# A change to a kernel

A Trainium2 kernel in raw Bass. Each change is traced through the code before it is run; then its result is given, and at the end why.

## The inputs

From the reference program:

~~~python
D_MODEL = 1024
BATCH = 1
SEQ = 256
DEPTH = 2
N_A_LAYERS = DEPTH // 2
N_B_LAYERS = DEPTH - N_A_LAYERS
N_DENSE_LAYERS = (DEPTH + 1) // 2
N_MOE_LAYERS = DEPTH // 2
SB_HEADS = 16
SB_HEAD_DIM = D_MODEL // SB_HEADS
MLA_HEADS = 16
Q_LORA_RANK = 384
KV_LORA_RANK = 256
QK_NOPE_DIM = 64
QK_ROPE_DIM = 32
V_HEAD_DIM = 64
ROPE_THETA = 10000.0
D_FF_DENSE = 2816
N_EXPERTS = 8
TOP_K = 2
D_FF_EXPERT = 3584
Q_BLOCK = 128
EXPERT_BLOCK = 128
EPS = 1e-6
kernel_name = "yoco_stickbreak_mla_moe_trunk"
_drawn_inputs = setup_inputs
def setup_inputs(seed: int = 0) -> dict:
    key = jax.random.key(seed)
    ks = iter(jax.random.split(key, 32))
    def w(shape, fan_in):
        return jax.random.normal(next(ks), shape, jnp.float32) * (fan_in ** -0.5)
    def g(shape):
        return 1.0 + 0.02 * jax.random.normal(next(ks), shape, jnp.float32)
    sb_w = SB_HEADS * SB_HEAD_DIM
    return {
        "x": jax.random.normal(next(ks), (BATCH, SEQ, D_MODEL), jnp.float32),
        "g_mix": g((DEPTH, D_MODEL)),
        "g_ffn": g((DEPTH, D_MODEL)),
        "sb_w_qkv": w((N_A_LAYERS, D_MODEL, 3 * sb_w), D_MODEL),
        "sb_w_o": w((N_A_LAYERS, sb_w, D_MODEL), sb_w),
        "kv_g_src": g((D_MODEL,)),
        "kv_w_a": w((D_MODEL, KV_LORA_RANK + QK_ROPE_DIM), D_MODEL),
        "kv_g_a": g((KV_LORA_RANK,)),
        "kv_w_b": w((KV_LORA_RANK, MLA_HEADS * (QK_NOPE_DIM + V_HEAD_DIM)), KV_LORA_RANK),
        "kv_g_k_nope": g((QK_NOPE_DIM,)),
        "kv_g_k_pe": g((QK_ROPE_DIM,)),
        "mla_w_q_a": w((N_B_LAYERS, D_MODEL, Q_LORA_RANK), D_MODEL),
        "mla_g_q_a": g((N_B_LAYERS, Q_LORA_RANK)),
        "mla_w_q_b": w((N_B_LAYERS, Q_LORA_RANK, MLA_HEADS * (QK_NOPE_DIM + QK_ROPE_DIM)), Q_LORA_RANK),
        "mla_g_q_nope": g((N_B_LAYERS, QK_NOPE_DIM)),
        "mla_g_q_pe": g((N_B_LAYERS, QK_ROPE_DIM)),
        "mla_w_o": w((N_B_LAYERS, MLA_HEADS * V_HEAD_DIM, D_MODEL), MLA_HEADS * V_HEAD_DIM),
        "ffn_w_gate": w((N_DENSE_LAYERS, D_MODEL, D_FF_DENSE), D_MODEL),
        "ffn_w_up": w((N_DENSE_LAYERS, D_MODEL, D_FF_DENSE), D_MODEL),
        "ffn_w_down": w((N_DENSE_LAYERS, D_FF_DENSE, D_MODEL), D_FF_DENSE),
        "moe_w_router": w((N_MOE_LAYERS, D_MODEL, N_EXPERTS), D_MODEL),
        "moe_b_router": 0.01 * jax.random.normal(next(ks), (N_MOE_LAYERS, N_EXPERTS), jnp.float32),
        "moe_w_gate": w((N_MOE_LAYERS, N_EXPERTS, D_MODEL, D_FF_EXPERT), D_MODEL),
        "moe_w_up": w((N_MOE_LAYERS, N_EXPERTS, D_MODEL, D_FF_EXPERT), D_MODEL),
        "moe_w_down": w((N_MOE_LAYERS, N_EXPERTS, D_FF_EXPERT, D_MODEL), D_FF_EXPERT),
    }
def setup_inputs(seed=0):
    import zlib
    import numpy as np
    out = dict(_drawn_inputs(seed))
    spreads = {}
    factors = {'kv_g_src': 8.0,
     'kv_g_a': 6.13,
     'kv_g_k_nope': 8.0,
     'kv_g_k_pe': 8.0,
     'mla_g_q_a': 6.618,
     'mla_g_q_nope': 8.0,
     'mla_g_q_pe': 8.0,
     'moe_b_router': 101.207}
    for name, (base, spread) in spreads.items():
        noise = np.random.default_rng([zlib.crc32(name.encode()), seed]).standard_normal(out[name].shape)
        drawn = base * np.exp(spread * noise) if base else spread * noise
        out[name] = __import__('jax').numpy.asarray(drawn.astype(out[name].dtype))
    for name, factor in factors.items():
        out[name] = (out[name] * factor).astype(out[name].dtype)
    return out
~~~

## The kernel

This version passes the check below. Parts that the changes do not touch are left out, as marked.

~~~python
from contextlib import ExitStack
import concourse.bass as bass
from concourse import mybir
ALL = slice(None)
F32 = mybir.dt.float32
F32R = mybir.dt.float32r
I32 = mybir.dt.int32
U32 = mybir.dt.uint32
ALU = mybir.AluOpType
ACT = mybir.ActivationFunctionType
AXX = mybir.AxisListType.X
P = 128
D = 1024
S = 256
# ... lines 15 to 20 stand in the diff
QH = 4
KH = 8
RQ = 384
RKV = 256
FD = 2816
FT = FD // P
FE = 3584
NE = 8
CH = 512
NC = FE // CH
# ... lines 31 to 38 left out
G_MIX0, G_FFN0, G_KV, G_MIX1, G_FFN1, G_KVA, G_QA, G_KN, G_QN = 0, 8, 16, 24, 32, 40, 42, 45, 46
# ... lines 40 to 43 left out
def plan(w):
# ... lines 45 to 47 left out
    for c in range(6):
        for q in range(2):
            out.append(("qkv", (4, CH), rows(w["qkv"], 4 * q, 4, c * CH, c * CH + CH)))
    for q in range(4):
        out.append(("sbo", (2, D), rows(w["sbo"], 2 * q, 2, 0, D)))
    for c in range(5):
        for m in ("gate", "up"):
            for q in range(2):
                out.append((m, (4, CH), rows(w[m], 4 * q, 4, c * CH, c * CH + CH)))
    for q in range(2):
        out.append(("tail", (4, 2, 256), [rows(w[m], 4 * q, 4, 5 * CH, FD) for m in ("gate", "up")]))
# ... lines 59 to 78 left out
def build(nc, x_d, gains_d, gpe_d, rope_d, gffn1_d, wr_d, br_d, w, eg, eu, ed, out_d):
    pre = plan(w)
    NPRE = len(pre)
    first = {}
# ... lines 83 to 87 left out
    with ExitStack() as ctx:
        base = (nc.sbuf_base + 63) // 64 * 64
        end = nc.sbuf_usable_end
        at = [base]
        def put(name, shape, dt=F32, off=None):
# ... lines 93 to 100 left out
            return nc.alloc_sbuf_tensor_at(name, shape, dt, offset=o)
        def sem(name):
            return ctx.enter_context(nc.semaphore(name))
# ... lines 104 to 108 left out
        xTh = put("xTh", [P, KD, S], F32R)
        xTl = put("xTl", [P, KD, S], F32R)
        ident = put("ident", [P, P])
        ones = put("ones", [P, P])
        before = put("before", [P, P])
        ntri = put("ntri", [P, P])
        nones = put("nones", [P, P])
# ... lines 116 to 124 left out
        one = put("one", [P, 1])
# ... lines 126 to 134 left out
        def lay(*items):
            o, got = arena, []
            for name, shape, dt in items:
                got.append(put(name, shape, dt, off=o))
                n = 4
                for s in shape[1:]:
# ... lines 141 to 149 stand in the diff
            ("kf", [P, T, HEADS, QK], F32), ("q2", [P, T, HEADS, QK], F32), ("v2", [P, T, HEADS, HD], F32),
            ("kT2", [P, HEADS, S], F32), ("qT2", [P, HEADS, S], F32))
        o = arena + 4 * (2 * T * HEADS * QK + T * HEADS * HD + HEADS * S)
        kva, qa = put("kva", [P, T, RKV + ROPE], off=o), put("qa", [P, T, RQ], off=o + 2304)
        cTh, cTl = put("cTh", [P, 2, S], F32R, off=o + 5376), put("cTl", [P, 2, S], F32R, off=o + 7424)
        aTh, aTl = put("aTh", [P, 3, S], F32R, off=o + 9472), put("aTl", [P, 3, S], F32R, off=o + 12544)
        o = arena + 4 * (2 * T * HEADS * QK + T * HEADS * HD)
        x2h, x2l = put("x2h", [P, KD, S], F32R, off=o), put("x2l", [P, KD, S], F32R, off=o + 4 * KD * S)
        mask, pm, pt, nm, sm, rc = lay(
            ("mask", [P, 384], F32), ("pm", [P, 4, 384], F32), ("pt", [P, 4, 384], F32),
            ("nm", [P, HEADS, 2], F32), ("sm", [P, HEADS, 2], F32), ("rc", [P, HEADS, 2], F32))
        (gbc, iota, onehot, ST, xgh, xgl, sl, hb, hTh, hTl, ysb, lg, mv, mi, ix, is1, is2, msk, gte, pex, ged,
         posm, cnt, rank, sel, slot, gt, ef, junk, tab) = lay(
            ("gbc", [P, D], F32), ("iota", [P, P], F32), ("onehot", [P, T, P], F32), ("ST", [P, S], F32),
            ("xgh", [P, KD, P], F32R), ("xgl", [P, KD, P], F32R), ("sl", [P, 2, CH], F32), ("hb", [P, 2, CH], F32),
            ("hTh", [P, 2, CH], F32R), ("hTl", [P, 2, CH], F32R), ("ysb", [P, D], F32),
# ... lines 166 to 170 left out
        ps = ctx.enter_context(nc.psum_tensor("ps", [P, 8, CH], F32))
        raw_landed = [sem(f"raw_landed{i}") for i in range(RAW)]
        hi_ready, lo_ready, units_used = sem("hi_ready"), sem("lo_ready"), sem("units_used")
        router_in, consts_in, ones_set, consts_ready = sem("router_in"), sem("consts_in"), sem("ones_set"), sem("consts_ready")
        x_in = [sem(f"x_in{t}") for t in range(T)]
        dve_done, act_done, pool_done = sem("dve_done"), sem("act_done"), sem("pool_done")
        sumsq_ready, squares_ready, rms_ready, xs_ready = sem("sumsq_ready"), sem("squares_ready"), sem("rms_ready"), sem("xs_ready")
# ... lines 178 to 184 stand in the diff
        silu_ready, h_ready, fTh_ready, fT_ready = (sem("silu_ready"), sem("h_ready"),
                                                              sem("fTh_ready"), sem("fT_ready"))
        low_squares, low_scaled, lowT_raw, lowTh_ready, lowT_ready = (
            sem("low_squares"), sem("low_scaled"), sem("lowT_raw"), sem("lowTh_ready"), sem("lowT_ready"))
        rope_ready, kpe_ready, v_out = sem("rope_ready"), sem("kpe_ready"), sem("v_out")
        heads_squared, k_normed, q_scaled, q_normed = sem("heads_squared"), sem("k_normed"), sem("q_scaled"), sem("q_normed")
        kqT_raw, qT_out, kT_out = sem("kqT_raw"), sem("qT_out"), sem("kT_out")
        sc_ready, max_ready, p_exp, p_ready = sem("sc_ready"), sem("max_ready"), sem("p_exp"), sem("p_ready")
        pT_raw, pT_ready, mask_ready = sem("pT_raw"), sem("pT_ready"), sem("mask_ready")
        logits_ready, wr_ready, gap_ready, gexp_ready = sem("logits_ready"), sem("wr_ready"), sem("gap_ready"), sem("gexp_ready")
        msk_ready, pos_ready, route_ready, gbc_in, iota_ready = (
            sem("msk_ready"), sem("pos_ready"), sem("route_ready"), sem("gbc_in"), sem("iota_ready"))
        onehot_ready, xgh_ready, aux_filled, aux_read = sem("onehot_ready"), sem("xgh_ready"), sem("aux_filled"), sem("aux_read")
        esilu_ready, eh_ready, ehT_raw, ehTh_ready, ehT_ready = (
            sem("esilu_ready"), sem("eh_ready"), sem("ehT_raw"), sem("ehTh_ready"), sem("ehT_ready"))
        ysb_ready, out_done = sem("ysb_ready"), sem("out_done")
# ... lines 201 to 207 left out
        def halves(u, kind=None):
            dims = pre[u][1] if kind is None else ((2, D) if kind == "down" else (4, CH))
# ... lines 210 to 213 left out
        class Units:
            def __init__(self, one_unit):
                self.n, self.one_unit = 0, one_unit
            def until(self, n):
                while self.n < min(n, NPRE):
                    self.one_unit(self.n, self.n, unit_floats(self.n))
                    self.n += 1
        block = ctx.enter_context(nc.Block())
        @block.sync
        def _(sp):
            for t in range(T):
                sp.dma_start(x[:, t, :], x_d[t * P:(t + 1) * P, :]).then_inc(x_in[t], 16)
            for dst, src in ((gains[:], gains_d), (gpe[:], gpe_d), (rope[:], rope_d.rearrange("(t p) a r -> p t a r", p=P))):
                sp.dma_start(dst, src).then_inc(consts_in, 16)
            for u, (_, dims, src) in enumerate(pre):
                if u >= RAW:
                    sp.wait_ge(lo_ready, u - RAW + 1)
                dst = shape_unit(raw[u % RAW], size(dims), *dims)
                if isinstance(src, list):
                    for m, part in enumerate(src):
                        sp.dma_start(dst[:, :, m, :], part).then_inc(raw_landed[u % RAW], 16)
                else:
                    sp.dma_start(dst, src).then_inc(raw_landed[u % RAW], 16)
            def load_item(j, e):
                for i, (kind, c, q) in enumerate(item_units):
                    s = (NPRE + i) % RAW
                    sp.wait_ge(lo_ready, j * NI + (NPRE + i - RAW + 1))
# ... lines 241 to 252 left out
            sp.wait_ge(route_ready, 1)
# ... lines 254 to 258 left out
            sp.wait_ge(aux_read, over * FILLS + (NE * FILLS + 6))
            for t in range(T):
                sp.dma_start(out_d[t * P:(t + 1) * P, :], x[:, t, :]).then_inc(out_done, 16)
            sp.wait_ge(out_done, 16 * T)
# ... lines 263 to 268 left out
        def _(act):
            for dst, src in ((wr[:], wr_d.rearrange("(k p) e -> p k e", p=P)), (br[:], br_d.partition_broadcast(P))):
                act.dma_start(dst, src).then_inc(router_in, 16)
            def round_unit(u, n, floats, j=None):
# ... lines 273 to 277 left out
                act.activation(hi[n % HI][:, 0:floats], raw[n % RAW][:, 0:floats], ACT.Copy).then_inc(hi_ready, 1)
            units = Units(round_unit)
            def mean_squares(n):
                for t in range(T):
# ... lines 282 to 287 left out
                    act.activation(xs[:, t, :], x[:, t, :], ACT.Square, scale=D ** -0.5,
                                   accum_out=ss[:, t:t + 1]).then_inc(squares_ready, 1)
                    act.wait_ge(squares_ready, k + 1)
                    act.activation(rt[:, t:t + 1], ss[:, t:t + 1], ACT.Sqrt, bias=eps[:]).then_inc(norm_root, 1)
            def norm_transposed(n, g):
                dst = x2h if n == 3 else xTh
                for b in range(4):
                    if n != 3:
                        act.wait_ge(xT_raw, turned(n, b + 1))
                    else:
                        act.wait_ge(xT_ready, 4 * 2 + b + 1)
                    if n:
                        act.wait_ge(units_used, norm_after[n])
                    for k in (2 * b, 2 * b + 1):
                        got = act.activation(dst[:, k, :], ps[:, 4 + b, (k % 2) * S:(k % 2 + 1) * S], ACT.Copy,
                                             scale=gains[:, g + k:g + k + 1])
                    got.then_inc(xTh_ready, 1)
# ... lines 305 to 311 stand in the diff
                act.wait_ge(units_used, first["qkv"] + 2 * c + 2)
                b = 4 * (c % 2)
                if c < 4:
                    dst = (qT if c < 2 else kT)[:, 4 * (c % 2):4 * (c % 2) + 4, :]
# ... lines 316 to 344 stand in the diff
                last = first["gate"] + 4 * c + (3 if c < 5 else 1)
                units.until(last + 4)
                act.wait_ge(units_used, last + 1)
                if c:
                    act.wait_ge(h_ready, c)
                b = 4 * (c % 2)
                act.activation(sg[:, 0:nt, :], ps[:, b:b + nt, 0:S], ACT.Silu).then_inc(silu_ready, 1)
                act.wait_ge(h_ready, c + 1)
# ... lines 353 to 360 stand in the diff
                for bank, cols, col, place in parts:
                    n = cols.stop - cols.start
                    act.activation(sq[:, place:place + n], ps[:, bank, cols], ACT.Square, scale=n ** -0.5,
                                   accum_out=ss[:, col:col + 1]).then_inc(low_squares, 1)
                act.wait_ge(low_squares, done + len(parts))
                a, b = parts[0][2], parts[-1][2] + 1
                act.activation(rt[:, a:b], ss[:, a:b], ACT.Sqrt, bias=eps[:]).then_inc(rms_ready, 1)
            def low_hi(k_tiles, dst, g, bank, n):
                act.wait_ge(lowT_raw, n)
                for k in range(k_tiles):
                    got = act.activation(dst[:, k, :], ps[:, bank + k // 2, (k % 2) * S:(k % 2 + 1) * S], ACT.Copy,
                                         scale=gains[:, g + k:g + k + 1])
# ... lines 373 to 375 left out
            def heads_root(i, parts):
                act.wait_ge(sumsq_ready, i + 1)
                for a, b, dim in parts:
                    got = act.activation(hr[:, i, a:b], hs[:, i, a:b], ACT.Sqrt, bias=eps[:], scale=1.0 / dim)
                got.then_inc(rms_ready, 1)
            units.until(first["kva"] + 4)
            act.wait_ge(units_used, first["kva"] + 2)
            low_roots(0, [(0, slice(0, RKV), 2, 0), (1, slice(0, RKV), 3, RKV),
                          (0, slice(RKV, RKV + ROPE), 4, 2 * RKV), (1, slice(RKV, RKV + ROPE), 5, 2 * RKV + ROPE)])
            units.until(first["kva"] + 5)
            low_hi(2, cTh, G_KVA, 0, 1)
            units.until(first["qa"] + 4)
            act.wait_ge(units_used, first["qa"] + 2)
            low_roots(4, [(2, slice(0, RQ), 6, D), (3, slice(0, RQ), 7, D + RQ)])
            units.until(first["qa"] + 5)
            low_hi(3, aTh, G_QA, 2, 2)
            for q in range(2):
# ... lines 393 to 395 left out
                heads_square(q, heads[:, :, :, 0:HD], 4 * 4 * HD)
                for n in range(2):
                    hh = slice(KH * q + 4 * n, KH * q + 4 * n + 4)
                    got = act.activation(v2[:, :, hh, :], heads[:, 2 * n:2 * n + 2, :, HD:2 * HD], ACT.Copy)
                got.then_inc(v_out, 1)
                heads_root(q, [(0, 16, HD)])
                units.until(first["kvb"] + q + 4)
            def k_out(g):
                act.wait_ge(kqT_raw, g + 1)
                act.activation(kT2[0:QK, 2 * g:2 * g + 2, :], ps[0:QK, g % 4, :].rearrange("p (h s) -> p h s", h=2),
                               ACT.Copy, scale=gains[0:QK, G_KN:G_KN + 1]).then_inc(kT_out, 1)
# ... lines 407 to 421 left out
            def pt_part(h):
                act.wait_ge(pT_raw, h + 1)
                act.activation(pt[:, h % 4, :], ps[:, 6 + h % 2, 0:384], ACT.Copy).then_inc(pT_ready, 1)
# ... lines 425 to 436 left out
            act.activation(pex[:], ged[:, :, 0], ACT.Exp).then_inc(gexp_ready, 1)
            act.wait_ge(route_ready, 1)
            items = act.value_load(tab[0:1, 0:1], min_val=NE, max_val=ITEMS)
            def gather_hi(half, fill, n, j):
                act.wait_ge(aux_filled, fill)
                if n is not None:
                    act.wait_ge(units_used, n)
                act.activation(xgh[:, 4 * half:4 * half + 4, :], ps[:, 7, :].rearrange("p (k s) -> p k s", s=P),
                               ACT.Copy).then_inc(xgh_ready, 1)
            def take_y(n):
                act.wait_ge(units_used, n)
                act.activation(ysb[:], ps[:, 4:6, :].rearrange("p b n -> p (b n)"), ACT.Copy).then_inc(ysb_ready, 1)
            for half in range(2):
                gather_hi(half, half + 1, None, None)
            with act.Fori(0, items) as j:
                done = [0]
# ... lines 453 to 456 left out
                def h_hi(c):
                    act.wait_ge(ehT_raw, j * NC + (c + 1))
                    act.activation(hTh[:, c % 2, :], ps[:, 6, :], ACT.Copy).then_inc(ehTh_ready, 1)
# ... lines 460 to 475 left out
        def _(dve):
            steps = [0]
            def after(ins):
                steps[0] += 1
                ins.then_inc(dve_done, 1)
                dve.wait_ge(dve_done, steps[0])
# ... lines 482 to 485 left out
            units = Units(subtract_unit)
            def normalise(n):
                for t in range(T):
                    dve.wait_ge(norm_root, T * (n - (n > 2)) + t + 1)
                    after(dve.reciprocal(rs[:, t:t + 1], rt[:, t:t + 1]))
                    dve.tensor_scalar(xs[:, t, :], x[:, t, :], rs[:, t:t + 1], None, ALU.mult).then_inc(xs_ready, 1)
            def norm_transposed(n, g):
                h, l = (x2h, x2l) if n == 3 else (xTh, xTl)
                for b in range(4):
                    dve.wait_ge(xTh_ready, 4 * n + b + 1)
                    for k in (2 * b, 2 * b + 1):
                        got = dve.scalar_tensor_tensor(
                            out=l[:, k, :], in0=ps[:, 4 + b, (k % 2) * S:(k % 2 + 1) * S], scalar=gains[:, g + k:g + k + 1],
                            in1=h[:, k, :].bitcast(F32), op0=ALU.mult, op1=ALU.subtract)
                    got.then_inc(xT_ready, 1)
            def add_projection(n, name, count):
                for t in range(T):
                    if t == 0:
                        dve.wait_ge(row0_ready, n + 1)
                    else:
                        dve.wait_ge(units_used, first[name] + count)
# ... lines 507 to 513 stand in the diff
                units.until(2 * c + 5)
            dve.wait_ge(router_in, 16 * 2)
# ... lines 516 to 538 stand in the diff
                last = first["gate"] + 4 * c + (3 if c < 5 else 1)
                units.until(last + 4)
                dve.wait_ge(silu_ready, c + 1)
                if c:
                    dve.wait_ge(fT_ready, c)
                b = 4 * (c % 2)
                dve.tensor_tensor(hm[:, 0:nt, :], sg[:, 0:nt, :], ps[:, b:b + nt, S:2 * S], ALU.mult).then_inc(h_ready, 1)
                dve.wait_ge(fTh_ready, c + 1)
                dve.tensor_tensor(fTl[:, 4 * c:4 * c + nt, :], hm[:, 0:nt, :], fTh[:, 4 * c:4 * c + nt, :].bitcast(F32),
                                  ALU.subtract).then_inc(fT_ready, 1)
# ... lines 549 to 556 stand in the diff
                dve.wait_ge(rms_ready, n)
                after(dve.reciprocal(rs[:, a:b], rt[:, a:b]))
            def low_lo(k_tiles, h, l, g, bank, n):
                dve.wait_ge(lowTh_ready, n)
                for k in range(k_tiles):
                    got = dve.scalar_tensor_tensor(out=l[:, k, :], in0=ps[:, bank + k // 2, (k % 2) * S:(k % 2 + 1) * S],
                                                   scalar=gains[:, g + k:g + k + 1], in1=h[:, k, :].bitcast(F32),
                                                   op0=ALU.mult, op1=ALU.subtract)
                got.then_inc(lowT_ready, 1)
            def heads_reciprocal(i):
                dve.wait_ge(rms_ready, 3 + i)
                after(dve.reciprocal(hi_[:, i, :], hr[:, i, :]))
            units.until(first["kva"] + 4)
            low_reciprocal(2, 6, 1)
            for t in range(T):
                dve.tensor_scalar(kva[:, t, 0:RKV], ps[:, t, 0:RKV], rs[:, 2 + t:3 + t], None, ALU.mult)
                dve.tensor_scalar(kva[:, t, RKV:RKV + ROPE], ps[:, t, RKV:RKV + ROPE], rs[:, 4 + t:5 + t], None,
                                  ALU.mult).then_inc(low_scaled, 1)
            units.until(first["kva"] + 5)
            low_lo(2, cTh, cTl, G_KVA, 0, 1)
            units.until(first["qa"] + 4)
            low_reciprocal(6, 8, 2)
            for t in range(T):
                dve.tensor_scalar(qa[:, t, :], ps[:, 2 + t, 0:RQ], rs[:, 6 + t:7 + t], None, ALU.mult).then_inc(low_scaled, 1)
            units.until(first["qa"] + 5)
            low_lo(3, aTh, aTl, G_QA, 2, 2)
            for q in range(2):
                b = 4 if q == 0 else 0
                dve.wait_ge(heads_squared, q + 1)
                dve.tensor_reduce(hs[:, q, :], sq[:, q * D:q * D + 16 * HD].rearrange("p (h d) -> p h d", d=HD), AXX,
                                  ALU.add).then_inc(sumsq_ready, 1)
                heads_reciprocal(q)
                heads = ps[:, b:b + 4, :].rearrange("p b (h d) -> p b h d", h=4)
                for n in range(2):
                    got = dve.tensor_tensor(
                        kf[:, :, KH * q + 4 * n:KH * q + 4 * n + 4, 0:HD], heads[:, 2 * n:2 * n + 2, :, 0:HD],
                        hi_[:, q, 8 * n:8 * n + 8].rearrange("p (t h) -> p t h", t=T).unsqueeze(3).to_broadcast([P, T, 4, HD]),
                        ALU.mult)
                got.then_inc(k_normed, 1)
                units.until(first["kvb"] + q + 4)
            for q in range(HEADS // QH):
# ... lines 598 to 602 left out
                dve.tensor_reduce(hs[:, i, 8:16], squares[:, :, HD:QK], AXX, ALU.add).then_inc(sumsq_ready, 1)
# ... lines 604 to 613 left out
            for g in range(8):
                dve.wait_ge(kqT_raw, 8 + g + 1)
                dve.tensor_scalar(qT2[0:QK, 2 * g:2 * g + 2, :],
                                  ps[0:QK, 4 + g % 4, :].rearrange("p (h s) -> p h s", h=2),
                                  gains[0:QK, G_QN:G_QN + 1], None, ALU.mult).then_inc(qT_out, 1)
# ... lines 619 to 625 left out
            def share_part(h):
                dve.wait_ge(p_exp, 2 * h + 2)
                after(dve.reciprocal(rc[:, h, :], sm[:, h, :]))
                dve.tensor_scalar(pm[:, h % 4, 0:P], pm[:, h % 4, 0:P], rc[:, h, 0:1], None, ALU.mult).then_inc(p_ready, 1)
                dve.tensor_scalar(pm[:, h % 4, P:384], pm[:, h % 4, P:384], rc[:, h, 1:2], None,
                                  ALU.mult).then_inc(p_ready, 1)
# ... lines 632 to 658 left out
            dve.tensor_tensor(msk[:], is1[:], is2[:], ALU.add).then_inc(msk_ready, 1)
# ... lines 660 to 703 left out
            def gather_lo(half, ready, fill):
                dve.wait_ge(xgh_ready, ready)
                dve.tensor_tensor(xgl[:, 4 * half:4 * half + 4, :], ps[:, 7, :].rearrange("p (k s) -> p k s", s=P),
                                  xgh[:, 4 * half:4 * half + 4, :].bitcast(F32), ALU.subtract).then_inc(aux_read, 1)
            def add_back(n, fill, col):
                t, half = n // 2, n % 2
                dve.wait_ge(aux_filled, fill)
                xo = x[:, t, half * CH:(half + 1) * CH]
                dve.scalar_tensor_tensor(out=xo, in0=ps[:, 7, :], scalar=gt[:, t, col], in1=xo,
                                         op0=ALU.mult, op1=ALU.add).then_inc(aux_read, 1)
# ... lines 714 to 716 left out
            with dve.Fori(0, items) as j:
                done = [0]
# ... lines 719 to 726 left out
                for c in range(NC):
# ... lines 728 to 740 left out
                    dve.tensor_tensor(hb[:, c % 2, :], sl[:, c % 2, :], ps[:, 2 * (c % 2) + 1, :], ALU.mult).then_inc(eh_ready, 1)
# ... lines 742 to 750 left out
        def _(pool):
            for tile, value in ((ident, 0.0), (ones, 1.0), (before, 1.0), (ntri, -1.0), (nones, -1.0), (eps, EPS), (one, 1.0)):
                pool.memset(tile[:], value).then_inc(ones_set, 1)
            pool.wait_ge(ones_set, 7)
            pool.affine_select(out=ident[:], in_=ident[:], compare_op=ALU.not_equal, fill=1.0, base=0,
                               pattern=[[-1, P]], channel_multiplier=1)
            pool.affine_select(out=before[:], in_=before[:], compare_op=ALU.is_gt, fill=0.0, base=0,
                               pattern=[[1, P]], channel_multiplier=-1)
            pool.iota(iota8[:], pattern=[[1, NE]], base=0, channel_multiplier=0, allow_small_or_imprecise_dtypes=True)
            pool.affine_select(out=ntri[:], in_=ntri[:], compare_op=ALU.is_ge, fill=0.0, base=0,
                               pattern=[[-1, P]], channel_multiplier=1).then_inc(consts_ready, 1)
            steps = [0]
            def after(ins):
                steps[0] += 1
                ins.then_inc(pool_done, 1)
                pool.wait_ge(pool_done, steps[0])
            pool.wait_ge(consts_in, 16 * 3)
            half = ROPE // 2
            for m in range(2):
                for t in range(T):
                    pool.tensor_tensor(ropeg[:, m, t, 0, :], rope[:, t, 0, :], gpe[:, m, :], ALU.mult)
                    pool.tensor_tensor(ropeg[:, m, t, 1, 0:half], rope[:, t, 1, 0:half], gpe[:, m, half:ROPE], ALU.mult)
                    got = pool.tensor_tensor(ropeg[:, m, t, 1, half:ROPE], rope[:, t, 1, half:ROPE], gpe[:, m, 0:half], ALU.mult)
            got.then_inc(rope_ready, 1)
            def rotate(v, other, m):
                n = v.shape[2]
                def factor(which, a, b):
                    return ropeg[:, m, :, which, a:b].unsqueeze(2).to_broadcast([P, T, n, b - a])
                pool.tensor_tensor(other[:, :, :, 0:half], v[:, :, :, half:ROPE], factor(1, 0, half), ALU.mult)
# ... lines 780 to 796 stand in the diff
            after(rotate(kpe, swapped[:, :, 0:1, :], 0))
            pool.tensor_copy(kf[:, :, :, HD:QK], kpe.to_broadcast([P, T, HEADS, ROPE])).then_inc(kpe_ready, 1)
            for q in range(HEADS // QH):
                pool.wait_ge(q_scaled, 2 * q + 1)
                if q:
                    pool.wait_ge(q_normed, q)
                rotate(q2[:, :, QH * q:QH * q + QH, HD:QK], swapped[:], 1).then_inc(q_normed, 1)
            pool.wait_ge(kqT_raw, 16)
            after(pool.memset(mask[:], 0.0))
            v = mask[:].rearrange("p (b n) -> p b n", b=3)[:, 0:3:2, :]
            pool.affine_select(out=v, in_=v, compare_op=ALU.is_ge, fill=NEG, base=0,
                               pattern=[[0, 2], [-1, P]], channel_multiplier=1).then_inc(mask_ready, 1)
            pool.wait_ge(x_added, 3 * T)
            pool.iota(iota[:], pattern=[[1, P]], base=0, channel_multiplier=0,
                      allow_small_or_imprecise_dtypes=True).then_inc(iota_ready, 1)
        @block.tensor
        def _(pe):
            def three(out, a, b, start, stop):
                pe.matmul(out, a[0], b[0], start=start, stop=False, skip_group_check=True)
                pe.matmul(out, a[0], b[1], start=False, stop=False, skip_group_check=True)
                return pe.matmul(out, a[1], b[0], start=False, stop=stop, skip_group_check=True)
# ... lines 818 to 830 left out
            def projection(name, a_h, a_l, tiles, wait_rows):
                def product(k, kk, t, wh, wl):
                    for half in range(2):
                        got = three(ps[:, 2 * t + half, :], both(a_h, a_l, ALL, k, slice(t * P, t * P + P)),
                                    both(wh, wl, ALL, kk, slice(half * CH, half * CH + CH)), k == 0, k == tiles - 1)
# ... lines 836 to 852 left out
            for c in range(6):
                b = 4 * (c % 2)
                if c >= 2:
                    pe.wait_ge(qkv_out, c - 1)
                for q in range(2):
                    wh, wl = split(first["qkv"] + 2 * c + q)
                    pe.wait_ge(xT_ready, 2 * q + 2)
                    for m in range(4 if c < 4 else T):
                        for kk in range(4):
                            k = 4 * q + kk
                            if c < 4:
                                got = three(ps[:, b + m, 0:S], both(wh, wl, ALL, kk, slice(m * P, m * P + P)),
                                            both(xTh, xTl, ALL, k, slice(0, S)), k == 0, k == 7)
                            else:
# ... lines 867 to 903 stand in the diff
                b = 4 * (c % 2)
                if c >= 2:
                    pe.wait_ge(h_ready, c - 1)
                u0 = first["gate"] + 4 * c
                if c < 5:
                    for n in range(2):
                        for q in range(2):
                            wh, wl = split(u0 + 2 * n + q)
                            pe.wait_ge(xT_ready, 4 + 2 * q + 2)
                            for m in range(4):
                                for kk in range(4):
                                    k = 4 * q + kk
                                    got = three(ps[:, b + m, n * S:(n + 1) * S], both(wh, wl, ALL, kk, slice(m * P, m * P + P)),
                                                both(xTh, xTl, ALL, k, slice(0, S)), k == 0 and n == 0, k == 7)
                            got.then_inc(units_used, 1)
                else:
                    for q in range(2):
                        wh, wl = split(u0 + q)
                        for m in range(2):
                            for kk in range(4):
                                for n in range(2):
                                    k = 4 * q + kk
                                    got = three(ps[:, b + m, n * S:(n + 1) * S], both(wh, wl, ALL, kk, n, slice(m * P, m * P + P)),
                                                both(xTh, xTl, ALL, k, slice(0, S)), k == 0 and n == 0, k == 7)
# ... lines 928 to 931 left out
            def low(u, q, cols, a_h, a_l, bank, norm):
                wh, wl = split(u + q)
                pe.wait_ge(xT_ready, 4 * norm + 2 * q + 2)
                for t in range(T):
                    for kk in range(4):
                        k = 4 * q + kk
                        got = three(ps[:, bank + t, 0:cols], both(a_h, a_l, ALL, k, slice(t * P, t * P + P)),
                                    both(wh, wl, ALL, kk, slice(0, cols)), k == 0, k == 7)
                got.then_inc(units_used, 1)
            def low_transposed(src, tiles, scaled, bank):
                pe.wait_ge(low_scaled, scaled)
                for k in range(tiles):
                    for t in range(T):
                        o = (k % 2) * S + t * P
                        got = pe.transpose(ps[:, bank + k // 2, o:o + P], src[:, t, k * P:(k + 1) * P], ident[:])
                got.then_inc(lowT_raw, 1)
            def kv_heads(q, bank, between=None):
# ... lines 949 to 1005 left out
            def score_part(h):
                if h >= 4:
                    pe.wait_ge(max_ready, h - 3)
                pe.matmul(ps[:, h % 4, 0:P], qT2[0:QK, h, 0:P], kT2[0:QK, h, 0:P], start=True, stop=True, skip_group_check=True)
                pe.matmul(ps[:, h % 4, P:384], qT2[0:QK, h, P:S], kT2[0:QK, h, :], start=True, stop=True,
                          skip_group_check=True).then_inc(sc_ready, 1)
            def turn_part(h):
                pe.wait_ge(p_ready, 2 * h + 2)
                if h >= 2:
                    pe.wait_ge(pT_ready, h - 1)
                for b in range(3):
                    got = pe.transpose(ps[:, 6 + h % 2, b * P:(b + 1) * P], pm[:, h % 4, b * P:(b + 1) * P], ident[:])
                got.then_inc(pT_raw, 1)
            for i in range(HEADS + 3):
                if i < HEADS:
                    score_part(i)
# ... lines 1022 to 1028 stand in the diff
            pe.wait_ge(wr_ready, 2)
            for t in range(T):
                for k in range(KD):
                    got = three(ps[:, 0, t * NE:(t + 1) * NE], both(xTh, xTl, ALL, k, slice(t * P, t * P + P)),
                                both(wrh, wrl, ALL, k), k == 0, k == KD - 1)
            got.then_inc(logits_ready, 1)
# ... lines 1035 to 1042 left out
            def gather(half, fill, onehots):
                if fill is not None:
                    pe.wait_ge(aux_read, fill)
# ... lines 1046 to 1052 left out
            def back(n, fill, ys):
                t, half = n // 2, n % 2
                pe.wait_ge(aux_read, fill)
                pe.wait_ge(ysb_ready, ys)
                pe.matmul(ps[:, 7, :], ST[:, t * P:(t + 1) * P], ysb[:, half * CH:(half + 1) * CH],
# ... lines 1058 to 1060 left out
            with pe.Fori(0, items) as j:
                pe.wait_ge(aux_read, j * FILLS + 2)
                done = [0]
                def item_split(kind):
                    n = NPRE + done[0]
                    done[0] += 1
                    pe.wait_ge(lo_ready, j * NI + (n + 1))
                    return halves(n, kind)
                def hidden(c, n):
                    for q in range(2):
                        wh, wl = item_split("gate")
# ... lines 1072 to 1152 left out
~~~

## The check

Each version is built for the chip and then run in the instruction-level simulator with its race detector on. The run must end, and the outputs must be finite and agree with the reference within bounds. A version can fail by a data race, a semaphore race, a deadlock, NaN or inf, wrong values, a read of memory that it has not written, or a refusal by the build. The simulator fills memory that was never written with NaN and refuses most reads of bytes that still belong to an earlier tile.

## Change 1, to the kernel above

~~~diff
--- before.py
+++ after.py
@@ -15,6 +15,8 @@
 T = S // P
 KD = D // P
 HEADS = 16
+GH = 4
+GROUPS = HEADS // GH
 HD = 64
 ROPE = 32
 QK = HD + ROPE
@@ -141,9 +143,10 @@
                     n *= s
                 o += (n + 31) // 32 * 32
             return got
-        qT, kT, v1, ab, ln_, spb, att = lay(
+        qT, kT, v1, lnp, spb, att = lay(
             ("qT", [P, KD, S], F32), ("kT", [P, KD, S], F32), ("v1", [P, T, D], F32),
-            ("ab", [P, 4, 384], F32), ("ln", [P, 4, 384], F32), ("spb", [P, 4, 384], F32), ("att", [P, 4, 384], F32))
+            ("lnp", [P, 2, 3, CH], F32), ("spb", [P, 2, 3, CH], F32), ("att", [P, 2, 3, CH], F32))
+        PARTS = (2, 0, 1)
         fTh, fTl, sg, hm = lay(("fTh", [P, FT, S], F32R), ("fTl", [P, FT, S], F32R),
                                ("sg", [P, 4, S], F32), ("hm", [P, 4, S], F32))
         kf, q2, v2, kT2, qT2 = lay(
@@ -178,7 +181,7 @@
         row0_ready, norm_root = sem("row0_ready"), sem("norm_root")
         xT_raw, xTh_ready, xT_ready = sem("xT_raw"), sem("xTh_ready"), sem("xT_ready")
         qkv_out = sem("qkv_out")
-        z_ready, lnp_ready, sp_ready = sem("z_ready"), sem("lnp_ready"), sem("sp_ready")
+        z_ready, negabs_ready, lnp_ready, sp_ready = sem("z_ready"), sem("negabs_ready"), sem("lnp_ready"), sem("sp_ready")
         spm_ready, expo_ready, att_exp, att_ready = sem("spm_ready"), sem("expo_ready"), sem("att_exp"), sem("att_ready")
         oT_raw, oTh_ready, oT_ready = sem("oT_raw"), sem("oTh_ready"), sem("oT_ready")
         x_added = sem("x_added")
@@ -305,7 +308,7 @@
             act.wait_ge(consts_ready, 1)
             mean_squares(0)
             act.wait_ge(consts_in, 16 * 3)
-            units.until(3)
+            units.until(1)
             norm_transposed(0, G_MIX0)
             for c in range(6):
                 units.until(2 * c + 5)
@@ -316,29 +319,36 @@
                     act.activation(dst, ps[:, b:b + 4, 0:S], ACT.Copy, scale=HD ** -0.5 if c < 2 else 1.0).then_inc(qkv_out, 1)
                 else:
                     act.activation(v1[:, :, (c - 4) * CH:(c - 3) * CH], ps[:, b:b + T, :], ACT.Copy).then_inc(qkv_out, 1)
-            def log_part(h):
-                act.wait_ge(z_ready, h + 1)
-                act.activation(ab[:, h % 4, :], ps[:, h % 4, 0:384], ACT.Abs).then_inc(act_done, 1)
-                act.wait_ge(act_done, 2 * h + 1)
-                act.activation(ln_[:, h % 4, :], ab[:, h % 4, :], ACT.Exp, scale=-1.0).then_inc(act_done, 1)
-                act.wait_ge(act_done, 2 * h + 2)
-                act.activation(ln_[:, h % 4, :], ln_[:, h % 4, :], ACT.Ln, bias=one[:]).then_inc(lnp_ready, 1)
-            def att_part(h):
-                act.wait_ge(expo_ready, h + 1)
-                act.activation(att[:, h % 4, :], ps[:, h % 4, 0:384], ACT.Exp).then_inc(att_exp, 1)
+            def exp_part(g):
+                for i, b in enumerate(PARTS):
+                    act.wait_ge(negabs_ready, 3 * g + i + 1)
+                    act.activation(lnp[:, g % 2, b, :], lnp[:, g % 2, b, :], ACT.Exp).then_inc(act_done, 1)
+            def log_part(g):
+                for i, b in enumerate(PARTS):
+                    act.wait_ge(act_done, 3 * g + i + 1)
+                    act.activation(lnp[:, g % 2, b, :], lnp[:, g % 2, b, :], ACT.Ln, bias=one[:]).then_inc(lnp_ready, 1)
+            def att_part(g):
+                for i, b in enumerate(PARTS):
+                    act.wait_ge(expo_ready, 3 * g + i + 1)
+                    act.activation(att[:, g % 2, b, :], ps[:, 3 * (g % 2) + b, :], ACT.Exp).then_inc(att_exp, 1)
             def head_out(layer, p):
                 act.wait_ge(oT_raw, 8 * layer + p + 1)
-                act.activation(xTh[:, p, :], ps[:, 4 + p % 2, 0:S], ACT.Copy).then_inc(oTh_ready, 1)
-            for i in range(HEADS + 4):
-                if i < HEADS:
-                    log_part(i)
-                if 2 <= i < HEADS + 2:
-                    att_part(i - 2)
-                if i >= 5 and i % 2 == 1:
-                    head_out(0, (i - 5) // 2)
+                act.activation(xTh[:, p, :], ps[:, (6, 4)[layer] + p % 2, 0:S], ACT.Copy).then_inc(oTh_ready, 1)
+            def group_out(g):
+                for p in range(GH // 2):
+                    head_out(0, g * GH // 2 + p)
+            for g in range(GROUPS + 1):
+                if g < GROUPS:
+                    exp_part(g)
+                if g:
+                    att_part(g - 1)
+                if g < GROUPS:
+                    log_part(g)
+                if g >= 2:
+                    group_out(g - 2)
+            group_out(GROUPS - 1)
             units.until(first["gate"] + 2)
             mean_squares(1)
-            units.until(first["gate"] + 3)
             norm_transposed(1, G_FFN0)
             for c in range(6):
                 nt = 4 if c < 5 else 2
@@ -353,8 +363,8 @@
                 act.activation(fTh[:, 4 * c:4 * c + nt, :], hm[:, 0:nt, :], ACT.Copy).then_inc(fTh_ready, 1)
             units.until(first["down"] + 11 + 2)
             mean_squares(2)
+            norm_transposed(2, G_KV)
             units.until(first["down"] + 11 + 3)
-            norm_transposed(2, G_KV)
             norm_transposed(3, G_MIX1)
             sq = xs[:].rearrange("p t d -> p (t d)")
             def low_roots(done, parts):
@@ -507,7 +517,7 @@
                     dve.tensor_tensor(x[:, t, :], x[:, t, :], ps[:, 2 * t:2 * t + 2, :].rearrange("p b n -> p (b n)"),
                                       ALU.add).then_inc(x_added, 1)
             normalise(0)
-            units.until(3)
+            units.until(1)
             dve.wait_ge(consts_in, 16 * 3)
             norm_transposed(0, G_MIX0)
             for c in range(6):
@@ -516,23 +526,38 @@
             dve.tensor_copy(wrh[:], wr[:]).then_inc(wr_ready, 1)
             dve.wait_ge(wr_ready, 1)
             dve.tensor_tensor(wrl[:], wr[:], wrh[:].bitcast(F32), ALU.subtract).then_inc(wr_ready, 1)
-            def softplus_part(h):
-                dve.wait_ge(lnp_ready, h + 1)
-                dve.scalar_tensor_tensor(out=spb[:, h % 4, :], in0=ps[:, h % 4, 0:384], scalar=0.0, in1=ln_[:, h % 4, :],
-                                         op0=ALU.max, op1=ALU.add).then_inc(sp_ready, 1)
+            def split_scores(g):
+                dve.wait_ge(z_ready, g + 1)
+                for b in PARTS:
+                    got = dve.tensor_scalar(spb[:, g % 2, b, :], ps[:, 3 * (g % 2) + b, :], 0.0, None, ALU.max)
+                after(got)
+                for b in PARTS:
+                    dve.scalar_tensor_tensor(out=lnp[:, g % 2, b, :], in0=spb[:, g % 2, b, :], scalar=-2.0,
+                                             in1=ps[:, 3 * (g % 2) + b, :], op0=ALU.mult, op1=ALU.add).then_inc(negabs_ready, 1)
+            def softplus_part(g):
+                for i, b in enumerate(PARTS):
+                    dve.wait_ge(lnp_ready, 3 * g + i + 1)
+                    dve.tensor_tensor(spb[:, g % 2, b, :], spb[:, g % 2, b, :], lnp[:, g % 2, b, :], ALU.add).then_inc(sp_ready, 1)
             def head_out(layer, p):
                 dve.wait_ge(oTh_ready, 8 * layer + p + 1)
-                dve.tensor_tensor(xTl[:, p, :], ps[:, 4 + p % 2, 0:S], xTh[:, p, :].bitcast(F32),
+                dve.tensor_tensor(xTl[:, p, :], ps[:, (6, 4)[layer] + p % 2, 0:S], xTh[:, p, :].bitcast(F32),
                                   ALU.subtract).then_inc(oT_ready, 1)
-            for i in range(HEADS + 4):
-                if i < HEADS:
-                    softplus_part(i)
-                if i >= 5 and i % 2 == 1:
-                    head_out(0, (i - 5) // 2)
+            def group_out(g):
+                for p in range(GH // 2):
+                    head_out(0, g * GH // 2 + p)
+            split_scores(0)
+            split_scores(1)
+            for g in range(GROUPS):
+                softplus_part(g)
+                if 2 <= g + 1 < GROUPS:
+                    split_scores(g + 1)
+                if g >= 2:
+                    group_out(g - 2)
+            group_out(GROUPS - 2)
+            group_out(GROUPS - 1)
             units.until(first["gate"] + 2)
             add_projection(0, "sbo", 4)
             normalise(1)
-            units.until(first["gate"] + 3)
             norm_transposed(1, G_FFN0)
             for c in range(6):
                 nt = 4 if c < 5 else 2
@@ -549,8 +574,8 @@
             units.until(first["down"] + 11 + 2)
             add_projection(1, "down", 11)
             normalise(2)
+            norm_transposed(2, G_KV)
             units.until(first["down"] + 11 + 3)
-            norm_transposed(2, G_KV)
             norm_transposed(3, G_MIX1)
             sq = xs[:].rearrange("p t d -> p (t d)")
             def low_reciprocal(a, b, n):
@@ -780,17 +805,15 @@
                 after(pool.tensor_tensor(other[:, :, :, half:ROPE], v[:, :, :, 0:half], factor(1, half, ROPE), ALU.mult))
                 after(pool.tensor_tensor(v, v, factor(0, 0, ROPE), ALU.mult))
                 return pool.tensor_tensor(v, v, other, ALU.add)
-            def diagonal(tile):
-                v = tile.rearrange("p (b n) -> p b n", b=3)[:, 0:3:2, :]
-                return pool.affine_select(out=v, in_=v, compare_op=ALU.is_gt, fill=0.0, base=0,
-                                          pattern=[[0, 2], [1, P]], channel_multiplier=-1)
-            for i in range(HEADS + 2):
-                if i < HEADS:
-                    pool.wait_ge(sp_ready, i + 1)
-                    diagonal(spb[:, i % 4, :]).then_inc(spm_ready, 1)
-                if i >= 2:
-                    pool.wait_ge(att_exp, i - 1)
-                    diagonal(att[:, (i - 2) % 4, :]).then_inc(att_ready, 1)
+            def diagonal(tile, part, done):
+                v = tile[:, part, :].rearrange("p (h n) -> p h n", h=GH if part == 2 else 2)[:, :, 0:P]
+                pool.affine_select(out=v, in_=v, compare_op=ALU.is_gt, fill=0.0, base=0,
+                                   pattern=[[0, v.shape[1]], [1, P]], channel_multiplier=-1).then_inc(done, 1)
+            for g in range(GROUPS):
+                for source, tile, done in ((sp_ready, spb, spm_ready), (att_exp, att, att_ready)):
+                    for i, b in enumerate(PARTS):
+                        pool.wait_ge(source, 3 * g + i + 1)
+                        diagonal(tile[:, g % 2], b, done)
             pool.wait_ge(rope_ready, 1)
             pool.wait_ge(low_scaled, 2)
             kpe = kva[:, :, RKV:RKV + ROPE].unsqueeze(2)
@@ -867,37 +890,54 @@
                                 got = three(ps[:, b + m, :], both(xTh, xTl, ALL, k, slice(m * P, m * P + P)),
                                             both(wh, wl, ALL, kk, slice(0, CH)), k == 0, k == 7)
                     got.then_inc(units_used, 1)
-            pe.wait_ge(qkv_out, 6)
-            def z_part(h):
-                if h >= 4:
-                    pe.wait_ge(att_exp, h - 3)
-                r = slice(HD * (h % 2), HD * (h % 2) + HD)
-                pe.matmul(ps[:, h % 4, 0:S], kT[r, h // 2, 0:P], qT[r, h // 2, :], start=True, stop=False, skip_group_check=True)
-                pe.matmul(ps[:, h % 4, S:384], kT[r, h // 2, P:S], qT[r, h // 2, P:S], start=False, stop=False,
-                          skip_group_check=True).then_inc(z_ready, 1)
-            def sum_part(h):
-                pe.wait_ge(spm_ready, h + 1)
-                sp0, sp1 = spb[:, h % 4, 0:S], spb[:, h % 4, S:384]
-                pe.matmul(ps[:, h % 4, 0:S], ntri[:], sp0, start=False, stop=False, skip_group_check=True)
-                pe.matmul(ps[:, h % 4, P:S], nones[:], sp1, start=False, stop=False, skip_group_check=True)
-                pe.matmul(ps[:, h % 4, S:384], ntri[:], sp1, start=False, stop=True, skip_group_check=True).then_inc(expo_ready, 1)
-            def v_part(layer, h, values, probs, ready):
-                p, r = h // 2, slice(HD * (h % 2), HD * (h % 2) + HD)
-                pe.wait_ge(ready, h + 1)
+            def z_part(g):
+                if g < 2:
+                    pe.wait_ge(qkv_out, 5 + g)
+                else:
+                    pe.wait_ge(att_exp, 3 * (g - 1))
+                b = 3 * (g % 2)
+                for i in range(GH):
+                    h = GH * g + i
+                    r = slice(HD * (h % 2), HD * (h % 2) + HD)
+                    pe.matmul(ps[:, b + i // 2, (i % 2) * S:(i % 2 + 1) * S], kT[r, h // 2, 0:P], qT[r, h // 2, :],
+                              start=i % 2 == 0, stop=False, skip_group_check=True)
+                    got = pe.matmul(ps[:, b + 2, i * P:(i + 1) * P], kT[r, h // 2, P:S], qT[r, h // 2, P:S],
+                                    start=i == 0, stop=False, skip_group_check=True)
+                got.then_inc(z_ready, 1)
+            def sum_part(g):
+                b = 3 * (g % 2)
+                sp = spb[:, g % 2]
+                pe.wait_ge(spm_ready, 3 * g + 1)
+                pe.matmul(ps[:, b + 2, :], ntri[:], sp[:, 2, :], start=False, stop=True, skip_group_check=True).then_inc(expo_ready, 1)
+                for i in range(2):
+                    pe.matmul(ps[:, b + i, :].rearrange("p (h n) -> p h n", h=2)[:, :, P:S], nones[:],
+                              sp[:, 2, i * S:(i + 1) * S].rearrange("p (h n) -> p h n", h=2),
+                              start=False, stop=False, skip_group_check=True)
+                    pe.wait_ge(spm_ready, 3 * g + 2 + i)
+                    pe.matmul(ps[:, b + i, :], ntri[:], sp[:, i, :], start=False, stop=True,
+                              skip_group_check=True).then_inc(expo_ready, 1)
+            def v_part(layer, h, values, probs0, probs1):
+                p, r, bank = h // 2, slice(HD * (h % 2), HD * (h % 2) + HD), (6, 4)[layer] + (h // 2) % 2
                 if h % 2 == 0 and p >= 2:
                     pe.wait_ge(oT_ready, 8 * layer + p - 1)
-                pe.matmul(ps[r, 4 + p % 2, 0:S], values(0, h), probs[:, h % 4, 0:S], start=True, stop=False, skip_group_check=True)
-                got = pe.matmul(ps[r, 4 + p % 2, P:S], values(1, h), probs[:, h % 4, S:384], start=False, stop=True,
-                                skip_group_check=True)
+                pe.matmul(ps[r, bank, 0:S], values(0, h), probs0, start=True, stop=False, skip_group_check=True)
+                got = pe.matmul(ps[r, bank, P:S], values(1, h), probs1, start=False, stop=True, skip_group_check=True)
                 if h % 2:
                     got.then_inc(oT_raw, 1)
-            for i in range(HEADS + 3):
-                if i < HEADS:
-                    z_part(i)
-                if 2 <= i < HEADS + 2:
-                    sum_part(i - 2)
-                if i >= 3:
-                    v_part(0, i - 3, lambda t, h: v1[:, t, h * HD:(h + 1) * HD], att, att_ready)
+            def values_part(g):
+                for i in range(GH):
+                    pe.wait_ge(att_ready, 3 * g + 2 + i // 2)
+                    v_part(0, GH * g + i, lambda t, h: v1[:, t, h * HD:(h + 1) * HD],
+                           att[:, g % 2, i // 2, (i % 2) * S:(i % 2 + 1) * S], att[:, g % 2, 2, i * P:(i + 1) * P])
+            z_part(0)
+            z_part(1)
+            for g in range(GROUPS):
+                sum_part(g)
+                if g:
+                    values_part(g - 1)
+                if g + 2 < GROUPS:
+                    z_part(g + 2)
+            values_part(GROUPS - 1)
             projection("sbo", xTh, xTl, KD, lambda k: pe.wait_ge(oT_ready, k + 1))
             transpose_x(1)
             for c in range(6):
@@ -1022,7 +1062,9 @@
                 if 2 <= i < HEADS + 2:
                     turn_part(i - 2)
                 if i >= 3:
-                    v_part(1, i - 3, lambda t, h: v2[:, t, h, :], pt, pT_ready)
+                    h = i - 3
+                    pe.wait_ge(pT_ready, h + 1)
+                    v_part(1, h, lambda t, h: v2[:, t, h, :], pt[:, h % 4, 0:S], pt[:, h % 4, S:384])
             projection("mlo", xTh, xTl, KD, lambda k: pe.wait_ge(oT_ready, 8 + k + 1))
             transpose_x(4)
             pe.wait_ge(xT_ready, 20)
~~~

### Trace

1. Hunks in order.
 - Constants `GH = 4`, `GROUPS = 4`.
 - Arena overlay: `ab`, `ln_` go; `lnp`, `spb`, `att` become [P, 2, 3, 512]; `PARTS = (2, 0, 1)`.
 - New semaphore `negabs_ready`.
 - ACT: `until(3)` to `until(1)`; layer-0 attention by groups of four heads; `head_out` banks 6/7 for layer 0; an `until` removed before norm 1; norm 2 moved ahead of an `until`.
 - DVE: the same `until` edits; new `split_scores`, `softplus_part`, `group_out`.
 - Pool: `diagonal` per part, counts of three per group.
 - PE: `z_part`, `sum_part`, `values_part`; score banks 0-2 and 3-5, output banks 6/7; layer 1 passes its probabilities explicitly.

2. Space. `qT`, `kT`, `v1` are 2048 floats each, 6144 together; the three new tiles are 3072 each, so the overlay is 15360 floats. The overlay with `kf` to `qT2` is 3072+3072+2048+4096+4096 = 16384. The new one stays below an existing one. `att` now lies at 12288..15359, over `hm` and `kva`. Those are written in the dense FFN or later, after `projection("sbo", ...)`, which PE issues after its last `att` read. No live overlap.

3. `until` edits. Could the rounding stall? ACT and DVE change by the same amounts, and units keep their order. `units.until(1)` is followed by `norm_transposed(0)` and then `until(5)` at c = 0. For norm 1, `until(first["gate"] + 2)` has already rounded all of sbo. For norm 2, `until(first["down"] + 11 + 2)` covers the 11 down units. Norm 3 on ACT waits `xT_ready` 9..12, from DVE's norm 2, which waits only on ACT's norm 2. No cycle appears; the inside of `round_unit` and `norm_after` are left out.

4. First scores. `z_part(0)` waits `qkv_out` 5: c = 4 used banks 0, 1, and c = 2 banks 0-3, all evacuated; q and k came from c = 0..3. `z_part(1)` waits 6, so c = 5's banks 4, 5 are free and `v1` is whole. Banks 6, 7 last held c = 3.

5. Accumulation flags. Bank b: head 0 has `start=i % 2 == 0`, columns 0..255; head 1 writes 256..511 without start. The Trainium skill's PSUM page says the first clears the bank's bits in the written quadrants, and a later write at clear bits overwrites. Bank b+2: only i = 0 starts, and the four heads take 128 disjoint columns. Each group's first matmul on a bank precedes the others, so no partial sum is lost.

6. Row tiles. Head 0 contracts partitions 0..63, head 1 64..127, and both write bank b and bank b+2. The Trainium skill's PSUM page warns that different row tiles may not access one bank at once; formerly neighbouring heads had different banks. Is there overlap? Order is h0→b (256 columns), h0→b+2 (128), h1→b (256), h1→b+2 (128), h2→b+1. The two h0 matmuls use the same rows, so h1→b can stream beside h0→b+2, a different bank; h1→b+2 follows 256 columns of h1→b, longer than h0's 128. h2→b+1 cannot start before h1→b+2, since matmuls start in order, and h2→b+2 comes 256 columns later. Streaming does not coincide in a bank by this count, though nothing but this timing separates drain edges. The suspicion stays as a residual risk.

7. DVE/ACT arithmetic. `spb = max(z, 0)`, then `lnp = -2*spb + z = -|z|`. The read of `spb` follows `after(got)`, on the last of three in-order ops. Each op has one PSUM input. Exp, Ln with bias one, then `spb + lnp` is the same softplus as before. ACT's Ln waits `act_done` 3g+i+1 and its Exp produced exactly that count.

8. `sum_part` bank hazard. The `nones` matmul on bank b (i = 0) runs after `spm_ready` 3g+1 alone, which covers part 2. Might DVE still read bank b in `split_scores`? `spm_ready` 3g+1 needs `lnp_ready` 3g+1; ACT issues `log_part(g)` only after `exp_part(g)` has waited `negabs_ready` 3g+3. All three DVE reads are complete. Closed by ACT's program order.

9. `sum_part` shapes. For i = 1, out is two 128-column runs (P:S of heads 2, 3) and the moving operand is `sp[:, 2, 256:512]`, heads 2, 3. `ntri` on 512 columns fits one bank. The result matches the old three matmuls per head. `sp[:, i, :]` is awaited at 3g+2+i, parts 0 and 1 being second and third in `PARTS`.

10. Pool. Part 2 gives [P, 4, 128], all diagonal; parts 0, 1 give [P, 2, 256] cut to 0:128, so the query-tile-1 half stays. Pattern counts are 4 or 2 by 128. Same blocks as the old 0:3:2.

11. Slots. `z_part(2)` waits `att_exp` 3 and `z_part(3)` waits 6: groups 0 and 1 fully read. `split_scores(2)` overwrites `spb` slot 0 after `z_ready` 3; PE's sums of group 0 ended before `att_exp` 3. `lnp` slot 0 was last read by `softplus_part(0)` on the same engine, and `split_scores(2)` overwrites it only behind the wait in `after(got)`. `att_part(2)` overwrites `att` slot 0 after `expo_ready` 7, from `sum_part(2)`, which PE issues after `values_part(0)`; matmuls complete in order. No hazard.

12. Deadlock walk.
 - PE: z0, z1, sum0, z2, sum1, val0, z3, sum2, val1, sum3, val2, val3.
 - ACT: exp0, log0, exp1, att0, log1, exp2, att1, log2, out0, exp3, att2, log3, out1, att3, out2, out3.
 - DVE: split0, split1, soft0, soft1, split2, soft2, split3, out0, soft3, out1, out2, out3.
 - exp2 needs split2, z2, att0: earlier on ACT. z3 needs att1, which needs sum1, soft1, log1.
 - Pool reaches group 1's softplus after att0. val1 needs `oT_ready` 1, 2 from DVE out0, after split3, which needs z3, already issued.
 - val2 needs out1, after soft3, after log3, after att2, after sum2. val3 needs out2, on ACT after att3, after sum3. No cycle.

13. Outputs. `values_part` waits 3g+2 for i = 0, 1 (parts 2, 0 done) and 3g+3 for i = 2, 3. Pair p = 2 returns to bank 6 after `oT_ready` 1. ACT and DVE both read `(6, 4)[layer] + p % 2`. Layer 1 keeps its bank and `pT_ready` wait.

14. After attention. The sbo projection writes banks 0-3; PE has passed `att_ready` 12, hence `att_exp` 12, so scores are evacuated. `transpose_x(1)` fills banks 4-7; banks 6, 7 are free after `oT_ready` 8, passed as `wait_ge(oT_ready, k + 1)` with k = 7. Some projection lines are left out. `act_done` now ends at 12 rather than 32; no later printed line waits on it.

15. Every printed wait, slot and shape closes. The riskiest new access is the `nones` matmul ahead of its own part's wait, closed by `exp_part` finishing before `log_part`. The remaining doubt is two row tiles sharing a bank, which would show as a bank conflict if the simulator models it. A pass is forecast.

Verdict before the run: it passes the check (chance of passing: 79 in 100).

### Result

The version failed with a data race.

~~~text
PsumBankConflict: PSUM bank conflict (core 0): PE WRITE(ps) and the earlier PE WRITE(ps) both use PSUM bank 0, partitions 0-31, and nothing orders them: the earlier instruction is PE instruction #497 and engine PE is only synchronized with PE instructions through #448. PSUM collision: two Tensor Engine matmuls from different row tiles (stationary operands at SBUF partitions 0 and 64, tiling mode 64x128) write the same PSUM bank quadrant (partitions 0-127 and 0-127) without ordering. The PE array runs different row tiles of one tiling mode concurrently; on trn2 this is NRT error 1004 (PSUM_COLLISION) at 4 or more fp32 columns per matmul and silently wrong sums at 1-2 columns.
Prior Instruction I-3448 :  PE Matmult wait:S[qkv_out]>=5 out=[dt.float32@ps_set:[[4096, 128], [1, 256]]] in=[dt.float32@qT_89_set:[[2048, 64], [1, 256]], dt.float32@kT_90_set:[[2048, 64], [1, 128]]] start_tensor_calc=True stop_tensor_calc=False tile_size=(64, 128) tile_position=(0, 0) 
Current Instruction I-3450 :  PE Matmult out=[dt.float32@ps_set+256:[[4096, 128], [1, 256]]] in=[dt.float32@qT_89_set+131072:[[2048, 64], [1, 256]], dt.float32@kT_90_set+131072:[[2048, 64], [1, 128]]] start_tensor_calc=False stop_tensor_calc=False tile_size=(64, 128) tile_position=(64, 0) 
~~~

## Trying a fix

Step 6 of the trace found this fault. The message's I-3448 and I-3450 are head 0's and head 1's `qT` products, at tile positions (0, 0) and (64, 0), both in bank 0; PE is synchronized only through #448, before #497. The repair issues heads 0 and 2, then waits on their completion before heads 1 and 3, covering banks b, b+1 and the shared b+2.

~~~diff
--- before.py
+++ after.py
@@ -183,4 +183,5 @@
         qkv_out = sem("qkv_out")
         z_ready, negabs_ready, lnp_ready, sp_ready = sem("z_ready"), sem("negabs_ready"), sem("lnp_ready"), sem("sp_ready")
+        z_even = sem("z_even")
         spm_ready, expo_ready, att_exp, att_ready = sem("spm_ready"), sem("expo_ready"), sem("att_exp"), sem("att_ready")
         oT_raw, oTh_ready, oT_ready = sem("oT_raw"), sem("oTh_ready"), sem("oT_ready")
@@ -897,5 +898,8 @@
                     pe.wait_ge(att_exp, 3 * (g - 1))
                 b = 3 * (g % 2)
-                for i in range(GH):
+                for i in (0, 2, 1, 3):
+                    if i == 1:
+                        got.then_inc(z_even, 1)
+                        pe.wait_ge(z_even, g + 1)
                     h = GH * g + i
                     r = slice(HD * (h % 2), HD * (h % 2) + HD)
~~~

Each group changes row tile once, behind `z_even` at `g + 1`, and a slot's next group already waits for `att_exp`. Heads 0 and 2 still start banks b and b+1, and head 0 still starts b+2, so the flags hold. Head 3's last product still signals `z_ready`. The self-wait counts only work already issued. The cost is one more semaphore and, in each group, a wait on PE. The main risk is a second fault that the early stop hid, in the new hand-offs or the moved `until` calls. Chance of passing: 86 in 100.

The patched version passed the check.

The run confirms that one `z_even` wait per group orders the even heads' products before the odd heads'. The patched version was not run on a chip. The patch cures the fault. It gives up the overlap of the row tiles between the even and odd heads: head 1's product in bank b now also waits for head 2's in bank b+1, while head 1's in b+2 needs that wait anyway.

## Why change 1 failed

The deciding rule is in the Trainium skill's PSUM page: different row tiles may not access one bank at the same time, and software must order them. Disjoint columns do not help. The kernel before the change used bank `h % 4`, so heads sharing a bank had one parity and one row tile.

A chip is exposed: the page measures error 1004 for such colliding writes. Whether this pair overlaps in time, with another matmul between, was not run.

The trace in hindsight. Step 6 found the right rule and the right sharing of banks, then set it aside with "Streaming does not coincide in a bank by this count". It assumed that 256- and 128-column lengths and in-order starts stand in for synchronization. The printed `z_part` of the failing version has no wait between its matmuls: its waits stand at the head and its only increment follows the last one. That was enough to forecast the data race. The message also says that the PE array runs different row tiles of one tiling mode concurrently, so start order gives no exclusion.

Step 15 said that every printed wait closes, although step 6 had left its suspicion open. The message settles what step 15 left open: the simulator does model the conflict, by an ordering test and not by a timing count.

Step 6's own remark, "formerly neighbouring heads had different banks", was the clue: the change removed the property that kept each bank to one row tile. The patched version leaves the banks shared and supplies the order instead.

To carry over. When a change packs several heads' matmuls into one PSUM bank, list each matmul's stationary start partition beside its bank; writes from two row tiles of one tiling mode into one bank and quadrant need a completion wait or an explicit drain between them, whatever their columns or streaming lengths.
